# A change to a kernel

A Trainium2 kernel in raw Bass. Each change is traced through the code before it is run; then its result is given, and at the end why.

## The inputs

From the reference program:

~~~python
D_MODEL = 1024
BATCH = 1
SEQ = 256
DEPTH = 4
N_MIXERS = 3
N_A_LAYERS = (DEPTH + 2) // 3
N_B_LAYERS = (DEPTH + 1) // 3
N_C_LAYERS = DEPTH // 3
RMS_EPS = 1e-6
CONV_W = 3
NA_HEAD_DIM = 64
NA_HEADS = D_MODEL // NA_HEAD_DIM
GRID_W = 64
NA_MAX_ROWS = 8
NA_COLS = 16
NA_QCOLS = 16
NA_SPAN = NA_QCOLS + NA_COLS
HYENA_ORDER = 2
HYENA_BANDS = 16
HYENA_EMB = 1 + 2 * HYENA_BANDS
HYENA_FILTER_HIDDEN = 64
HYENA_DECAY_TARGET = 1e-2
HYENA_FAST_DECAY = 0.3
HYENA_SLOW_DECAY = 1.5
FFN_HIDDEN = ((8 * D_MODEL + 3 * 256 - 1) // (3 * 256)) * 256
DEPTH_2 = 1
N_META = 16
CHUNK = 128
META_PAD = (-N_META) % CHUNK
RET_HEADS = 8
RET_DK = 64
RET_DV = 128
RET_QK_W = RET_HEADS * RET_DK
RET_V_W = RET_HEADS * RET_DV
MLA_HEADS = 8
MLA_Q_RANK = 384
MLA_KV_RANK = 256
MLA_NOPE = 64
MLA_ROPE = 32
MLA_DV = 64
MLA_QK = MLA_NOPE + MLA_ROPE
D_FF = ((-(-8 * D_MODEL // 3) + 255) // 256) * 256
ROPE_BASE = 10000.0
GN_EPS = 1e-5
D_IN = int(sum(SPLIT_SIZES))
def setup_inputs(seed=0):
    out = dict(first_inputs(seed))
    for name, value in second_inputs(seed + 1).items():
        if name != "x":
            out[name + "_2"] = value
    return out
def setup_inputs(seed=0):
    import zlib
    import numpy as np
    out = dict(_drawn_inputs(seed))
    spreads = {}
    factors = {'b_q_norm_g': 8.0,
     'b_k_norm_g': 8.0,
     'b_rpb': 8.0,
     'c_short_b': 7.004,
     'c_f_b1': 8.0,
     'c_f_b2': 8.0,
     'c_f_freq': 8.0,
     'norm_mix_w_2': 8.0,
     'ret_gn_w_2': 8.0,
     'mla_q_norm_w_2': 8.0,
     'mla_kv_norm_w_2': 8.0,
     'norm_ffn_w_2': 7.53}
    for name, (base, spread) in spreads.items():
        noise = np.random.default_rng([zlib.crc32(name.encode()), seed]).standard_normal(out[name].shape)
        drawn = base * np.exp(spread * noise) if base else spread * noise
        out[name] = __import__('jax').numpy.asarray(drawn.astype(out[name].dtype))
    for name, factor in factors.items():
        out[name] = (out[name] * factor).astype(out[name].dtype)
    return out
~~~

## The kernel

This version passes the check below. Parts that the changes do not touch are left out, as marked.

~~~python
import math
from contextlib import ExitStack
import numpy as np
import concourse.bass as bass
from concourse import mybir
F32 = mybir.dt.float32
F32R = mybir.dt.float32r
ALU = mybir.AluOpType
ACT = mybir.ActivationFunctionType
AXX = mybir.AxisListType.X
P = 128
D = 1024
C = D // P
SEQ, META = 256, 16
L = SEQ + META
# ... lines 16 to 33 left out
def _vec_layout():
    at = 0
    for name, n in (("mix_g", DEPTH * C), ("ffn_g", DEPTH * C), ("a_conv", 2 * 3 * C), ("c_conv", 3 * 24),
                    ("c_bias", 24), ("c_skip", 2 * C), ("mix_w2", C), ("ffn_w2", C), ("final_w", C), ("gn_w", C),
# ... lines 38 to 42 left out
NVEC = _vec_layout()
# ... lines 44 to 50 left out
NCON = _con_layout()
# ... lines 52 to 56 left out
class Phase:
    def __init__(self, name, panels, k, panel0, tile0, bank0, tiles, block0):
        self.name, self.n, self.k, self.p0, self.t0, self.b0 = name, panels, k, panel0, tile0, bank0
# ... lines 60 to 87 left out
YR = {"in0": 0, "in3": C, "mrg": 2 * C}
# ... lines 89 to 93 left out
class Chain:
    def __init__(self, eng, sem):
        self.eng, self.sem, self.n = eng, sem, 0
    def __call__(self, ins):
        self.n = self.n + 1
        ins.then_inc(self.sem, 1)
        self.eng.wait_ge(self.sem, self.n)
def build(nc, a, out):
    ctx = ExitStack()
    def sem(name):
        return ctx.enter_context(nc.semaphore(name))
# ... lines 105 to 115 left out
    x = sb("x", [P, C, L])
    hyx = overlay("hyx", [("ab", [P, 2, 2, HC], F32), ("ut", [P, 2, HC], F32), ("am", [P, 2, HC], F32)])
    mlx = overlay("mlx", [("s", [P, 3, 2, L], F32), ("pt", [P, 2, 3, SEQ], F32)])
    xh = sb("xh", [P, C, L], F32R)
    xl = sb("xl", [P, C, L], F32R)
    vec = sb("vec", [P, NVEC])
    con = sb("con", [P, NCON])
# ... lines 123 to 135 left out
    start = overlay("start", [("conv", [P, 40 * 256], F32), ("filt_in", [EMB, SEQ + P], F32),
                              ("filt_w2", [FHID, P], F32), ("filt_x", [P, SEQ], F32)])
    filt_in, filt_w2, filt_x = start["filt_in"], start["filt_w2"], start["filt_x"]
    ffn = overlay("ffn", [("hh", [P, FC, L], F32R), ("hl", [P, FC, L], F32R)])
    Y = [("yh", [P, C, L], F32R), ("yl", [P, C, L], F32R)]
    cm = overlay("conv", Y + [("c", [P, C, SEQ], F32), ("cv", [P, C, SEQ], F32), ("cu", [P, 2, SEQ + 2], F32)])
# ... lines 142 to 156 left out
    RETY = [("retyh", [P, C, L], F32R), ("retyl", [P, C, L], F32R)]
# ... lines 158 to 164 left out
        return t[:].rearrange("p a b -> p (a b)")[:, 0:MH * MDV]
    mla_vt = [flat(silu), flat(square), flat(gate)]
    latent_sq = [silu[:, 0, :], silu[:, 1, :], square[:, 0, :], square[:, 1, :], gate[:, 0, :]]
    latent_rr = [sumsq, root]
    uv = [rt["t"][:, 4 * i:4 * i + 2, :].rearrange("p a b -> p (a b)")[:, 0:MH * MDV] for i in range(2)]
    ml = overlay("mla", ML0 + [("c", [P, 6, L], F32), ("kr", [P, 2, L], F32),
                               ("q", [P, 2, SEQ], F32), ("pad", [P, 8 * L - 2 * SEQ], F32),
                               ("res", [P, C, SEQ], F32), ("qraw", [P, SEQ], F32), ("k", [P, 2, L], F32),
                               ("mx", [P, 3, 2], F32), ("sm", [P, 3, 2], F32), ("rs", [P, 3, 2], F32),
                               ("pad2", [P, RH * SEQ - SEQ - 2 * L - 18], F32), ("g", [P, 16, SEQ], F32),
                               ("uq", [P, 3, MH * MQK], F32), ("uk", [P, 2, MH * NOPE], F32),
                               ("pad3", [P, SEQ + RH * RW + 6 * SEQ + 3 * D - 16 * SEQ - 3 * MH * MQK - 2 * MH * NOPE],
                                F32), ("tab", [P, NMTAB], F32)]) | mlx
    def filter_parts(n):
        return [hy["H"][:, 1, 2 * p:2 * p + 2, :] if n == 0 else hy["ab"][:, p] for p in range(2)]
    def magnitudes(n):
        return hy["frY"][:, 0:2, :] if n == 0 else hy["am"][:]
    def spectrum_bank(n, i):
        return bank[(0, 1, 2, 0, 2)[i] + (0 if n else 4)]
    def back_bank(u, j):
        return bank[j + (4 if u == 3 else 0)]
    def sum_bank(n):
        return bank[3 if n else 7]
    pair = gate[:].rearrange("p a b -> p (a b)")[:, 0:HC]
    middle = square[:].rearrange("p a b -> p (a b)")[0:1, 0:HC]
    mg = overlay("mrg", ML0 + [("yh2", [P, C, L], F32R), ("yl2", [P, C, L], F32R), ("r", [P, C, SEQ], F32)])
    def v(name, m=0):
        return vec[:, bass.ds(VEC[name] + m, 1)]
    def k_(name, n, rows=P):
        return con[0:rows, CON[name]:CON[name] + n]
    ident, ones = k_("ident", P), k_("ones", P)
    A = slice(META, L)
    B = slice(0, L)
    Q = slice(0, SEQ)
    def roped_cols(i):
        return A if i < 4 else B
    def latent_cols(g):
# ... lines 202 to 207 stand in the diff
    x_hi, x_lo = sem("x_hi"), sem("x_lo")
    norm_total, root_ready, rinv_ready = sem("norm_total"), sem("root_ready"), sem("rinv_ready")
    squared, sum_added = sem("squared"), sem("sum_added")
    gate_silu, hid_ready, hid_hi, hid_lo = sem("gate_silu"), sem("hid_ready"), sem("hid_hi"), sem("hid_lo")
    y_ready, y_hi, y_lo = sem("y_ready"), sem("y_hi"), sem("y_lo")
    dve_chain, act_chain, pool_chain = sem("dve_chain"), sem("act_chain"), sem("pool_chain")
    eps_set = sem("eps_set")
    filt_ps, filt_arg, filt_sin = sem("filt_ps"), sem("filt_arg"), sem("filt_sin")
    bias_loaded, bias_masked = sem("bias_loaded"), sem("bias_masked")
    na = {s: sem(f"na_{s}") for s in ("loaded", "squared", "sums", "k_root", "k_inv", "spread", "k_ready", "q_root",
                                      "q_ready", "vps", "vt", "scores", "biased", "exp", "p", "turned", "pt", "out")}
    hs = {s: sem(f"hy_{s}") for s in ("tables", "filter_in", "ws", "F", "ab", "abs", "am", "norm", "inv", "Hps", "even",
                                      "middle", "wings", "H", "turned", "ut", "U", "Y", "back", "z")}
    re = {s: sem(f"ret_{s}") for s in ("loaded", "tab", "lg", "e", "E", "silu", "rot", "roped", "vps", "vt", "scores",
                                       "sd", "yps", "squared", "yc", "vps2", "var", "rr")}
    ms = {s: sem(f"mla_{s}") for s in ("loaded", "tab", "uv", "squared", "sums", "ln", "mean", "rr", "normed", "krot", "kr", "vps", "vt",
                                       "qps", "qraw", "rot", "q", "kps", "k", "scores", "max", "exp", "p",
                                       "turned", "pt", "out")}
    gate_on = sem("gate_on")
    first_squares = sem("first_squares")
    conv_in, first_tap = sem("conv_in"), sem("first_tap")
    out_ready, stored = sem("out_ready"), sem("stored")
    SUMS = C + 1
    block = ctx.enter_context(nc.Block())
    ATT_V = [(PH["in1"].b0 + 16) % 4, (PH["in1"].b0 + 17) % 4]
    ATT_O = [(PH["in1"].b0 + 18) % 4, (PH["in1"].b0 + 19) % 4]
    GATE = PH["in_gate"]
    RET_Y = [bank[(GATE.b0 + 2) % 4], bank[(GATE.b0 + 3) % 4]]
    def gate_place(j):
        if j == 15:
            return 5, GATE.t0 + j + 4
        return (GATE.b0 + j % 2) % 4, GATE.t0 + j + (1 if j < 2 else 3)
    def unit_heads(u):
        return [4 * (u // 2) + u % 2 + 2 * i for i in range(2)]
    def by_column(ap):
        return ap.rearrange("p (c r) -> p r c", r=GRID_ROWS)
    def by_row(ap):
        return ap.rearrange("p (r c) -> p r c", r=GRID_ROWS)
    def tiles_out(ph):
# ... lines 247 to 258 stand in the diff
                p = ph.p0 + first + j + 4 * i
                slot = (ph.p0 + first + j) % RING
                if ph.p0 + first >= RING:
                    sp.wait_ge(panel_lo, p - RING + 1)
                sp.dma_start(raw[:, slot, 0:width], src[ph.block0 + first + j + 4 * i]).then_inc(loaded[slot], 16)
            if n >= 8:
                with sp.Fori(0, n // 4) as i:
                    for j in range(4):
                        one(i, j)
                for j in range(n % 4):
                    one(n // 4, j)
            else:
                for j in range(n):
                    one(0, j)
        def filter_inputs(n):
            half, order = n % 2, n // 2
            for r in range(2):
                sp.dma_start(hy["w3"][FHID * r:FHID * r + FHID, :, :],
                             a["filt_w3"][:, 2 * order:2 * order + 2, half * HC:(half + 1) * HC])\
                    .then_inc(hs["filter_in"], 16)
            sp.dma_start(hy["decay"][:], a["decay"][:, :, half * HC:(half + 1) * HC])\
                .then_inc(hs["filter_in"], 16)
# ... lines 281 to 287 stand in the diff
                sp.dma_start(at["tab"][:], a["att_tab"]).then_inc(na["loaded"], 16)
                for q in range(4):
                    panels(ph, 8 + 4 * q, 4)
                    sp.dma_start(at["bias"][:, 2 * q:2 * q + 2], a["bias"][:, 2 * q:2 * q + 2]).then_inc(bias_loaded, 16)
                panels(ph, 24, ph.n - 24)
            elif name == "in2":
                panels(ph, 0, 8)
                sp.wait_ge(panel_used, ph.p0)
                sp.dma_start(hy["fdft"][:], a["fdft"]).then_inc(hs["tables"], 16)
                sp.dma_start(hy["idft"][:], a["idft"]).then_inc(hs["tables"], 16)
                sp.dma_start(hy["hdft"][:], a["hdft"]).then_inc(hs["tables"], 16)
                filter_inputs(0)
                panels(ph, 8, 16)
            elif name == "out2":
                for n in range(1, 4):
                    if n == 2:
                        panels(ph, 0, 4)
                    sp.wait_ge(hs["ab"], 2 * n)
                    sp.wait_ge(hs["ws"], n)
                    filter_inputs(n)
                panels(ph, 4, 4)
            elif name == f"down{DEPTH - 1}":
                sp.wait_ge(panel_used, PH[f"up{DEPTH - 1}"].p0)
                sp.dma_start(rx["rel"][:], a["ret_rel"]).then_inc(re["loaded"], 16)
                sp.dma_start(rx["dec"][:], a["decays"].broadcast_to([P, 2, RH])).then_inc(re["loaded"], 16)
                sp.dma_start(rt["tab"][:], a["ret_tab"]).then_inc(re["tab"], 16)
                panels(ph, 0, ph.n)
            elif name == "in_gate":
                panels(ph, 0, 4)
                sp.wait_ge(re["vps"], 8)
                sp.wait_ge(re["roped"], 8)
                sp.dma_start(ml["tab"][:], a["mla_tab"]).then_inc(ms["tab"], 16)
                panels(ph, 4, 4)
                panels(ph, 8, 3)
                sp.wait_ge(re["scores"], 2)
                for i in range(2):
                    sp.dma_start(uv[i], a["uv"][:, i, :]).then_inc(ms["uv"], 16)
                panels(ph, 11, 5)
                sp.wait_ge(re["yps"], RH)
                sp.wait_ge(re["sd"], RH)
                sp.dma_start(ml["uq"][:], a["uq"]).then_inc(ms["loaded"], 16)
                sp.dma_start(ml["uk"][:], a["uk"]).then_inc(ms["loaded"], 16)
            else:
                panels(ph, 0, ph.n)
        for m in range(C):
            sp.wait_ge(out_ready, m + 1)
            sp.dma_start(out[:, m, :], x[:, m, A]).then_inc(stored, 16)
        sp.wait_ge(stored, 16 * C)
    @block.tensor
    def _(pe):
        def panel(ph, i, j, hi, lo, cols, ready, place=None):
# ... lines 339 to 357 left out
                        pe.wait_ge(ready[0], ready[1] + k + 1)
                    wc = slice(w * P, (w + 1) * P)
                    first = k == 0
                    last = k == (FC - 1 if ph.k == K11 else len(ks) - 1)
                    pe.matmul(ps, whi[:, slot, wc], hi[:, k, cols], start=first, stop=False)
                    pe.matmul(ps, whi[:, slot, wc], lo[:, k, cols], start=False, stop=False)
                    mm = pe.matmul(ps, wlo[:, slot, wc], hi[:, k, cols], start=False, stop=last)
                    w += 1
            mm.then_inc(panel_used, 1)
        def first_panels(ph, hi, lo, cols, ready, norm, norm_cols):
            for j in range(2):
                pe.wait_ge(panel_lo, ph.p0 + j + 1)
                pe.wait_ge(bank_free, ph.t0 + j + 1)
            for k in range(K8):
                if k == 4 and norm:
                    total(norm, norm_cols)
                pe.wait_ge(ready[0], ready[1] + k + 1)
                for j in range(2):
                    slot = (ph.p0 + j) % RING
                    ps = bank[(ph.b0 + j) % 4][:, 0:cols.stop - cols.start]
                    wc = slice(k * P, (k + 1) * P)
                    pe.matmul(ps, whi[:, slot, wc], hi[:, k, cols], start=k == 0, stop=False)
                    pe.matmul(ps, whi[:, slot, wc], lo[:, k, cols], start=False, stop=False)
                    mm = pe.matmul(ps, wlo[:, slot, wc], hi[:, k, cols], start=False, stop=k == K8 - 1)
                    if k == K8 - 1:
                        mm.then_inc(panel_used, 1)
        def total(norm, cols):
            if norm:
                pe.wait_ge(sum_added, SUMS * norm)
                mm = pe.matmul(bank[7][:, cols], ones, sumsq[:, cols], start=True, stop=True)
            else:
                pe.wait_ge(first_squares, 1)
                for k in range(C):
                    mm = pe.matmul(bank[7][:, cols], ones, cm["cv"][:, k, :], start=k == 0, stop=k == C - 1)
            mm.then_inc(norm_total, 1)
        def product(name, hi, lo, cols, ready, norm=None):
            ph = PH[name]
# ... lines 395 to 402 stand in the diff
                    for j in range(4):
                        panel(ph, i, j, hi, lo, cols, ready)
            else:
                for i in range(first, rounds):
                    for j in range(4):
                        panel(ph, i, j, hi, lo, cols, ready)
            for j in range(ph.n % 4):
                panel(ph, rounds, j, hi, lo, cols, None)
        def filter_layer(layer):
            if layer == 0:
                pe.wait_ge(filt_loaded, 32)
                w, y = filt_in[:, SEQ:SEQ + P], filt_in[:, 0:SEQ]
            else:
                pe.wait_ge(filt_sin, 1)
                w, y = filt_w2[:], filt_hid[0:FHID, :]
            pe.matmul(bank[6][:, 0:SEQ], w, y, start=True, stop=True).then_inc(filt_ps, 1)
        def attention(norm):
            ph = PH["in1"]
            def tab(name, at0, n, rows=P):
                return at["tab"][0:rows, ATAB[name] + at0:ATAB[name] + at0 + n]
            def head_sums(m):
                pe.wait_ge(na["squared"], m + 1)
                if m < 8:
                    pe.matmul(bank[4][0:NH, 0:SEQ], tab("kind", NH * m, NH), at["sq"][:, m % 4, :], start=m == 0,
                              stop=m == 7).then_inc(na["sums"], 1)
                else:
                    for r in range(2):
                        mm = pe.matmul(bank[5][:, NH * r + 2 * (m - 8):NH * r + 2 * (m - 8) + 2],
                                       at["sq"][:, m % 4, r * P:(r + 1) * P], tab("pair", 0, 2), start=True, stop=True)
                    mm.then_inc(na["sums"], 1)
            def spread(m):
                if m == 0:
                    pe.wait_ge(na["k_inv"], 1)
                if m >= 4:
                    pe.wait_ge(na["k_ready"], 2 * (m // 2) - 2)
                pe.matmul(bank[6 + m // 2 % 2][:, SEQ * (m % 2):SEQ * (m % 2) + SEQ], tab("spread", P * m, P, NH),
                          at["kr"][:], start=True, stop=True).then_inc(na["spread"], 1)
# ... lines 440 to 486 left out
            first_panels(ph, xh, xl, A, (x_lo, C * norm), norm, A)
# ... lines 488 to 509 left out
        def hyena(norm):
# ... lines 511 to 550 left out
            def out_slices(ks):
                po = PH["out2"]
                for k in ks:
                    pe.wait_ge(y_lo, YBASE["in2"] + k + 1)
                    for j in range(3):
# ... lines 556 to 563 left out
                        mm = pe.matmul(ps, wlo[:, slot, wc], hy["yh"][:, k, A], start=False, stop=k == C - 1)
                        if k == C - 1:
                            mm.then_inc(panel_used, 1)
            ph = PH["in2"]
            first_panels(ph, xh, xl, A, (x_lo, C * norm), norm, A)
# ... lines 569 to 614 left out
            out_slices(range(HJ, C))
            for j in range(3, 8):
                panel(PH["out2"], j // 4, j % 4, hy["yh"], hy["yl"], A, None)
        def retention_in(norm):
            ph = PH["in_ret"]
            first_panels(ph, xh, xl, A, (x_lo, C * norm), norm, B)
# ... lines 621 to 703 left out
        def latent():
# ... lines 705 to 721 left out
            for t in range(MH + 4):
# ... lines 723 to 732 left out
                if 2 <= t < 10:
                    if t == 2:
                        pe.wait_ge(y_lo, YBASE["ret"] + C)
# ... lines 736 to 739 left out
                    if h:
                        pe.wait_ge(ms["q"], h)
                    pe.matmul(bank[1][0:MQK, Q], rot, ml["qraw"][0:MQK, :], start=True,
                              stop=True).then_inc(ms["rot"], 1)
                    for i in range(2):
                        mm = pe.matmul(bank[0][0:NOPE, B], ml["uk"][:, i, h * NOPE:(h + 1) * NOPE],
                                       latents[:, 3 + i, :], start=i == 0, stop=i == 1)
                    mm.then_inc(ms["kps"], 1)
                h = t - 4
                if 0 <= h < MH:
                    pe.wait_ge(ms["pt"], h + 1)
                    if h >= 2 and h % 2 == 0:
                        pe.wait_ge(y_lo, YBASE["mla"] + h // 2)
                    rows = slice(MDV * (h % 2), MDV * (h % 2) + MDV)
                    for r, (t0, tn) in enumerate(JT):
                        mm = pe.matmul(bank[2][rows, Q], mla_vt[r][0:tn, h * MDV:(h + 1) * MDV],
                                       ml["pt"][0:tn, h % 2, r, :], start=r == 0, stop=r == 2)
                    mm.then_inc(ms["out"], 1)
                h = t - 1
                if 0 <= h < MH:
                    pe.wait_ge(ms["q"], h + 1)
                    pe.wait_ge(ms["k"], h + 1)
                    if h:
                        pe.wait_ge(ms["exp"], h)
                    for r, (t0, tn) in enumerate(QT):
                        mm = pe.matmul(bank[3 + r][0:tn, B], ml["q"][0:MQK, h % 2, t0:t0 + tn],
                                       ml["k"][0:MQK, h % 2, :], start=True, stop=True)
                    mm.then_inc(ms["scores"], 1)
                h = t - 3
                if 0 <= h < MH:
                    pe.wait_ge(ms["p"], h + 1)
                    if h:
                        pe.wait_ge(ms["pt"], h)
                    for r, (t0, tn) in enumerate(JT):
                        for q, (q0, qn) in enumerate(QT):
                            o = q0 + (SEQ if r == 2 else 0)
                            mm = pe.transpose(bank[6 + r % 2][0:tn, o:o + qn], ml["s"][0:qn, h % 3, q, t0:t0 + tn],
# ... lines 777 to 785 stand in the diff
                attention(norm)
            elif kind == "hyena":
                hyena(norm)
            else:
                product(f"in{layer}", xh, xl, A, (x_lo, C * norm), norm)
            if layer == 0:
                filter_layer(1)
            norm += 1
            bufs = {"conv": cm, "attention": at, "hyena": hy}[kind]
            if kind != "hyena":
                product(f"out{layer}", bufs["yh"], bufs["yl"], A, (y_lo, YBASE[f"in{layer}"]))
            product(f"up{layer}", xh, xl, A, (x_lo, C * norm), norm)
            norm += 1
            product(f"down{layer}", ffn["hh"], ffn["hl"], A, (hid_lo, FC * layer))
        retention_in(norm)
        norm += 1
        retention()
        latent()
        product("mla_out", ml["yh"], ml["yl"], A, None)
        product("w_o", mg["yh2"], mg["yl2"], A, (y_lo, YBASE["mrg"]))
        product("up4", xh, xl, A, (x_lo, C * norm), norm)
        norm += 1
        product("down4", ffn["hh"], ffn["hl"], A, (hid_lo, FC * DEPTH))
        total(norm, A)
        assert norm + 1 == NORMS
    def steps(eng, ph, first, n, step, chain=None, per=0, ahead=4, loop=True):
        crossing = first + n == ph.n and ph.next_k != ph.k
        rounds = n // 4 - (1 if crossing else 0)
        def one(i, j, split):
            step(i, j, split)
        if rounds > 1 and loop:
            start = chain.n if chain else 0
            with eng.Fori(0, rounds) as i:
                if chain:
                    chain.n = start + i * per
                for j in range(4):
                    one(i, j, ph.k)
# ... lines 823 to 834 left out
    def _(act):
# ... lines 836 to 847 left out
        def only_split(ph, first=0, n=None):
# ... lines 849 to 851 left out
        def residual_split(ph, gain, norm, cols):
            half = ph.k == K11
            def step(i, j, k):
                m = j // 2 + 2 * i if half else j + 4 * i
                if not half or j % 2:
# ... lines 857 to 860 left out
                    nc.scalar.activation(square[:, (j // 2 if half else j) % 2, cols], x[:, m, cols],
                                         ACT.Square).then_inc(squared, 1)
                split_hi(ph, 0, i, j, k)
            steps(act, ph, 0, ph.n, step, loop=gain is not None)
        def conv_tap(name, m):
            base = VEC["c_conv"] if name == "in2" else VEC["a_conv"] + (int(name[2:]) // 3) * 3 * C
            return vec[:, bass.ds(base + m, 1)]
        def first_taps(ph, first, n):
            def step(i, j, k):
# ... lines 870 to 874 left out
                else:
                    act.wait_ge(conv_in, TAPS[ph.name] - (24 if ph.name == "in3" else 0) + j + 1 + 4 * i)
                    src, dst, bias = cm["cu"][:, j % 2, 0:SEQ], cm["cv"][:, m, :], 0.0
# ... lines 878 to 901 left out
        def attention():
            ph = PH["in1"]
            def square(m):
# ... lines 905 to 907 left out
                nc.scalar.activation(at["sq"][:, m % 4, :], at["qkv"][:, m, :], ACT.Square,
# ... lines 909 to 1002 left out
        def retention():
            act.wait_ge(bank_free, tiles_out(PH["in_ret"]))
            act.wait_ge(re["E"], RH)
            for i in range(8):
# ... lines 1007 to 1013 left out
                if 2 <= i < 7:
                    c, cols = i - 2, latent_cols(0 if i - 2 < QR // P else 1)
                    act.wait_ge(bank_free, PH["in_mla"].t0 + c + 5)
                    nc.scalar.activation(latent_sq[c][:, cols], latents[:, c, A if c < QR // P else B],
                                         ACT.Square).then_inc(ms["squared"], 1)
# ... lines 1019 to 1028 left out
            for g in range(RH // 2):
                split_hi(GATE, 0, 0, 3 * g, K8)
                split_hi(GATE, 0, 0, 3 * g + 1, K8)
                for h in (2 * g, 2 * g + 1):
# ... lines 1033 to 1035 left out
                    nc.scalar.activation(gate[:, h % 2, Q], RET_Y[h % 2][:, Q], ACT.Square).then_inc(re["squared"], 1)
# ... lines 1037 to 1047 left out
        def latent():
# ... lines 1049 to 1061 left out
            act.wait_ge(bank_free, GATE.t0 + 8 + 4)
            nc.scalar.activation(g8, g8, ACT.Sigmoid).then_inc(gate_on, 1)
            for t in range(MH + 3):
                h = t
                if h < MH:
                    act.wait_ge(ms["qps"], h + 1)
                    if h:
                        act.wait_ge(ms["q"], h)
                    nc.scalar.copy(ml["qraw"][0:MQK, :], bank[0][0:MQK, Q]).then_inc(ms["qraw"], 1)
                    act.wait_ge(ms["kps"], h + 1)
                    if h >= 2:
                        act.wait_ge(ms["scores"], h - 1)
                    nc.scalar.copy(ml["k"][NOPE:MQK, h % 2, :], keys_roped[NOPE:MQK, 0, :])
                    nc.scalar.copy(ml["k"][0:NOPE, h % 2, :], bank[0][0:NOPE, B]).then_inc(ms["k"], 1)
                h = t - 3
                if 0 <= h < MH:
                    act.wait_ge(ms["turned"], h + 1)
                    if h >= 2:
                        act.wait_ge(ms["out"], h - 1)
                    nc.scalar.copy(ml["pt"][:, h % 2, 0, :], bank[6][:, Q])
                    nc.scalar.copy(ml["pt"][0:JT[2][1], h % 2, 2, :], bank[6][0:JT[2][1], SEQ:2 * SEQ])
                    nc.scalar.copy(ml["pt"][:, h % 2, 1, :], bank[7][:, Q]).then_inc(ms["pt"], 1)
                h = t - 1
                if 0 <= h < MH:
                    act.wait_ge(ms["max"], h + 1)
                    if h >= 3:
                        act.wait_ge(ms["turned"], h - 2)
                    for r, (t0, tn) in enumerate(QT):
                        e = nc.scalar.activation(ml["s"][0:tn, h % 3, r, :], bank[3 + r][0:tn, B], ACT.Exp,
                                                 bias=ml["mx"][0:tn, h % 3, r:r + 1], scale=MQK ** -0.5,
                                                 accum_out=ml["sm"][0:tn, h % 3, r:r + 1])
                    e.then_inc(ms["exp"], 1)
                if t == 0:
                    split_hi(GATE, 0, 0, 15, K8)
                if 2 <= t < 10:
                    split_hi(PH["ret_out"], 0, 0, t - 2, K8)
            g8 = gate_rows[:, 8:16, :]
# ... lines 1099 to 1112 stand in the diff
            norm_root(norm, A)
            norm += 1
            if kind == "conv":
                only_split(ph, 0, 8)
                if layer == 0:
                    filter_sine(0)
                first_taps(ph, 8, 8)
                y_high(ph, 16, 8, cm["yh"], A, YR[f"in{layer}"])
                if layer == 0:
                    filter_sine(1)
            elif kind == "attention":
                attention()
            else:
                hyena()
            residual_split(PH[f"out{layer}"], ("ffn_g", layer * C), norm, A)
            norm_root(norm, A)
            norm += 1
            gates(PH[f"up{layer}"], layer, A)
            last = layer == DEPTH - 1
            residual_split(PH[f"down{layer}"], ("mix_w2", 0) if last else ("mix_g", (layer + 1) * C), norm,
                           B if last else A)
        norm_root(norm, B)
        norm += 1
        retention_in()
        retention()
        latent()
        ph_mo = PH["mla_out"]
        for j in range(4):
            for u in range(2):
                m = 2 * j + u
                act.wait_ge(y_ready, YR["mrg"] + m + 1)
                nc.scalar.copy(mg["yh2"][:, m, A], hid[:, u, Q]).then_inc(y_hi, 1)
            split_hi(ph_mo, 0, 0, j, K8)
        residual_split(PH["w_o"], ("ffn_w2", 0), norm, A)
        norm_root(norm, A)
        norm += 1
        gates(PH["up4"], DEPTH, A)
        residual_split(PH["down4"], None, norm, A)
        norm_root(norm, A)
# ... lines 1152 to 1158 stand in the diff
            bias = at["bias"][:].rearrange("p u (i r) k -> p (u i) (r k)", i=2)
            mask = at["tab"][:, ATAB["mask"]:ATAB["mask"] + 2 * P]
            for h in range(NH):
                pool.wait_ge(panel_lo, PH["up0"].p0 + 26 + h)
                nc.gpsimd.tensor_tensor(bias[:, h], bias[:, h], mask, ALU.add).then_inc(bias_masked, 1)
        mask_bias()
    def dve_steps(*args):
        steps(nc.vector, *args, ahead=3)
    @block.vector
    def _(dve):
        link = Chain(dve, dve_chain)
        V = nc.vector
        def split_lo(ph, first, i, j, k):
            if k is None:
                return
            p = ph.p0 + first + j + 3
            dve.wait_ge(panel_hi, p + 1 + 4 * i)
            V.tensor_tensor(wlo[:, p % RING, 0:k * P], raw[:, p % RING, 0:k * P],
                            whi[:, p % RING, 0:k * P].bitcast(F32), ALU.subtract).then_inc(panel_lo, 1)
        def norm_inv(norm, cols):
            dve.wait_ge(root_ready, norm + 1)
            V.tensor_scalar(mean_sq[:, cols], bank[7][:, cols], 1.0 / D, EPS, ALU.mult, ALU.add)
            link(V.reciprocal(rinv[:, cols], root[:, cols]))
            link(V.scalar_tensor_tensor(out=newton[:, cols], in0=mean_sq[:, cols], scalar=-0.5, in1=rinv[:, cols],
                                        op0=ALU.mult, op1=ALU.mult))
            link(V.tensor_tensor(newton[:, cols], newton[:, cols], rinv[:, cols], ALU.mult))
            V.scalar_tensor_tensor(out=rinv[:, cols], in0=newton[:, cols], scalar=1.5, in1=rinv[:, cols],
                                   op0=ALU.add, op1=ALU.mult).then_inc(rinv_ready, 1)
            dve.wait_ge(rinv_ready, norm + 1)
        def x_low(m, gain, cols, norm):
            dve.wait_ge(x_hi, C * norm + m + 1)
            V.scalar_tensor_tensor(out=xl[:, m, cols], in0=x[:, m, cols], scalar=gain,
                                   in1=xh[:, m, cols].bitcast(F32), op0=ALU.mult,
                                   op1=ALU.subtract).then_inc(x_lo, 1)
        def residual(ph, gain, cols, norm, next_cols):
            w = slice(0, cols.stop - cols.start)
            V.memset(sumsq[:], 0.0).then_inc(sum_added, 1)
            def step(i, j, k):
# ... lines 1197 to 1204 left out
                if not half or j % 2:
                    if gain is not None:
                        x_low(m, v(gain[0], gain[1] + m), next_cols, norm)
                    dve.wait_ge(squared, C * (norm - 1) + m + 1)
# ... lines 1209 to 1212 left out
        def scaled(ph, first, n, dst, keep=None):
# ... lines 1214 to 1226 left out
        def feed_forward(ph, index, cols):
            w = slice(0, cols.stop - cols.start)
            g0 = index * FC
# ... lines 1230 to 1251 left out
        def short_conv(layer):
            ph, ai = PH[f"in{layer}"], layer // 3
            link(V.memset(cm["cu"][:], 0.0))
            dve_steps(ph, 0, 8, scaled(ph, 0, 8, lambda j, m: cm["c"][:, m, :]))
            if layer == 0:
                filter_argument(0)
            def conv_step(i, j, k):
                m = j + 4 * i
                cu, cv = cm["cu"][:, j % 2], cm["cv"][:, m, :]
                w = VEC["a_conv"] + ai * 3 * C
# ... lines 1262 to 1265 left out
                V.tensor_tensor(cu[:, 1:SEQ + 1], up[:, j % 2, 0:SEQ], cm["c"][:, m, :], ALU.mult).then_inc(conv_in, 1)
                split_lo(ph, 8, i, j, k)
                dve.wait_ge(first_tap, TAPS[ph.name] + j + 1 + 4 * i)
                for t in (1, 2):
                    link(V.scalar_tensor_tensor(out=cv, in0=cu[:, t:t + SEQ], scalar=vec[:, bass.ds(w + t * C + m, 1)],
                                                in1=cv, op0=ALU.mult, op1=ALU.add))
            dve_steps(ph, 8, 8, conv_step, link, 8)
            ready0, y0 = YR[f"in{layer}"], YBASE[f"in{layer}"]
            def step(i, j, k):
# ... lines 1275 to 1279 left out
                V.tensor_tensor(hid[:, j % 2, 0:SEQ], up[:, j % 2, 0:SEQ], cm["cv"][:, m, :],
# ... lines 1281 to 1283 left out
                V.tensor_tensor(cm["yl"][:, m, A], hid[:, j % 2, 0:SEQ], cm["yh"][:, m, A].bitcast(F32),
                                ALU.subtract).then_inc(y_lo, 1)
            dve_steps(ph, 16, 8, step)
        def y_from_bank(bufs, c, ps, cols, y0, order=lambda ap: ap):
# ... lines 1288 to 1369 left out
        def hyena():
            ph = PH["in2"]
            link(V.memset(hy["rawz"][:], 0.0))
            def conv_step(i, j, k):
# ... lines 1374 to 1380 left out
                for t in (1, 2):
                    link(V.scalar_tensor_tensor(out=z, in0=rz[:, t:t + SEQ],
                                                scalar=vec[:, bass.ds(VEC["c_conv"] + t * 24 + m, 1)], in1=z,
                                                op0=ALU.mult, op1=ALU.add))
            dve_steps(ph, 0, 12, conv_step, link, 8)
            def wing_weights(n):
                dve.wait_ge(hs["filter_in"], 48 * (n + 1))
                V.scalar_tensor_tensor(out=pair, in0=hy["w3"][:, 1, :], scalar=con[:, CON["sign"]:CON["sign"] + 1],
# ... lines 1389 to 1430 left out
            for n in range(4):
# ... lines 1432 to 1453 left out
                for j in range(HJ):
# ... lines 1455 to 1457 left out
                    link(V.tensor_scalar(t, z[:, cc, :], v("c_skip", order * C + cc), None, ALU.mult))
# ... lines 1459 to 1572 left out
                if 0 <= h < MH and h % 2:
                    dve.wait_ge(ms["out"], h + 1)
                    y_from_bank(ml, h // 2, bank[2][:, Q], A, YBASE["mla"])
                h = t - 2
                if 0 <= h < MH:
                    dve.wait_ge(ms["exp"], h + 1)
                    link(V.reciprocal(ml["rs"][:, h % 3, :], ml["sm"][:, h % 3, :]))
                    for r, (t0, tn) in enumerate(QT):
                        s = ml["s"][0:tn, h % 3, r, :]
                        e = V.tensor_scalar(s, s, ml["rs"][0:tn, h % 3, r:r + 1], None, ALU.mult)
                    e.then_inc(ms["p"], 1)
                if t == 0:
                    gate_tile(15)
                if 2 <= t < 10:
                    j = t - 2
                    dve.wait_ge(panel_used, ph_ro.p0 + j + 1)
                    dve.wait_ge(gate_on, 1)
                    V.tensor_tensor(mg["r"][:, j, :], bank[5][:, Q], gate_rows[:, j, :], ALU.mult).then_inc(bank_free, 1)
                    split_lo(ph_ro, 0, 0, j, K8)
                h = t
                if h < MH:
                    q = ml["q"][0:MQK, h % 2, :]
                    dve.wait_ge(ms["qraw"], h + 1)
                    if h >= 2:
                        dve.wait_ge(ms["scores"], h - 1)
                    V.tensor_tensor(q, ml["qraw"][0:MQK, :], cos[:, A], ALU.mult)
                    dve.wait_ge(ms["rot"], h + 1)
                    link(V.tensor_tensor(up[0:MQK, 0, Q], bank[1][0:MQK, Q], sin[:, A], ALU.mult))
                    V.tensor_tensor(q, q, up[0:MQK, 0, Q], ALU.add).then_inc(ms["q"], 1)
                h = t - 1
                if 0 <= h < MH:
                    dve.wait_ge(ms["scores"], h + 1)
                    for r in range(2):
                        e = V.tensor_reduce(ml["mx"][:, h % 3, r:r + 1], bank[3 + r][:, B], AXX, ALU.max)
                    link(e)
                    V.tensor_scalar(ml["mx"][:, h % 3, :], ml["mx"][:, h % 3, :], -MQK ** -0.5, None,
                                    ALU.mult).then_inc(ms["max"], 1)
# ... lines 1610 to 1621 stand in the diff
        def filter_argument(layer):
            dve.wait_ge(filt_ps, layer + 1)
            F_, S_ = slice(0, P), slice(0, SEQ)
            arg, turns, r = up[F_, 0, S_], up[F_, 1, S_], filt_x[:]
            bias = v(("f_b1", "f_b2")[layer])[F_, :]
            link(V.tensor_scalar(arg, bank[6][F_, S_], bias, v("f_freq")[F_, :], ALU.add, ALU.mult))
            link(V.tensor_scalar(turns, arg, 1 / (2 * math.pi), ROUND, ALU.mult, ALU.add))
            link(V.tensor_scalar(turns, turns, -ROUND, None, ALU.add))
            link(V.scalar_tensor_tensor(out=arg, in0=turns, scalar=-TWO_PI_HI, in1=arg, op0=ALU.mult, op1=ALU.add))
# ... lines 1631 to 1636 stand in the diff
            norm += 1
            if kind == "conv":
                short_conv(layer)
                if layer == 0:
                    filter_argument(1)
            elif kind == "attention":
                attention()
            else:
                hyena()
            residual(PH[f"out{layer}"], ("ffn_g", layer * C), A, norm, A)
            norm_inv(norm, A)
            norm += 1
            feed_forward(PH[f"up{layer}"], layer, A)
            last = layer == DEPTH - 1
            residual(PH[f"down{layer}"], ("mix_w2", 0) if last else ("mix_g", (layer + 1) * C), A, norm,
                     B if last else A)
        norm_inv(norm, B)
        norm += 1
        retention()
        latent()
        dve.wait_ge(gate_on, 2)
        ph_mo = PH["mla_out"]
        for j in range(4):
            dve.wait_ge(panel_used, ph_mo.p0 + j + 1)
            for u in range(2):
                m = 2 * j + u
                V.tensor_tensor(up[:, u, Q], bank[(ph_mo.b0 + m) % 4][:, Q], gate_rows[:, 8 + m, :],
                                ALU.mult).then_inc(bank_free, 1)
                dve.wait_ge(bank_free, ph_mo.t0 + m + 5)
                V.tensor_tensor(hid[:, u, Q], up[:, u, Q], mg["r"][:, m, :], ALU.add).then_inc(y_ready, 1)
            split_lo(ph_mo, 0, 0, j, K8)
            for u in range(2):
                m = 2 * j + u
                dve.wait_ge(y_hi, YBASE["mrg"] + m + 1)
                V.tensor_tensor(mg["yl2"][:, m, A], hid[:, u, Q], mg["yh2"][:, m, A].bitcast(F32),
                                ALU.subtract).then_inc(y_lo, 1)
        residual(PH["w_o"], ("ffn_w2", 0), A, norm, A)
# ... lines 1674 to 1678 left out
        for m in range(C):
# ... lines 1680 to 1682 left out
def shape_constants():
    f = np.float32
    con = np.zeros((P, NCON), f)
    con[:, CON["ident"]:CON["ident"] + P] = np.eye(P)
    con[:, CON["ones"]:CON["ones"] + P] = 1
    con[:, CON["sign"]] = np.where(np.arange(P) < FHID, 1, -1)
# ... lines 1689 to 1719 left out
    lag = np.arange(RW)[None] + META - SEQ - i[:, None]
# ... lines 1721 to 1750 left out
    return con, att, ret, rel, mla, fdft, hdft, idft, z[steps].T, decay
def lay_out(w):
    cols = lambda t: t.reshape(-1, P).T
# ... lines 1754 to 1788 left out
    vec = np.concatenate([
# ... lines 1790 to 1794 left out
    con, att_tab, ret_tab, ret_rel, mla_tab, fdft, hdft, idft, zT, decay = shape_constants()
# ... lines 1796 to 1802 left out
    return {
        "xT": chunked(w["x"][0].T), "metaT": chunked(w["meta_tokens_2"].T), "vec": vec, "con": con,
        "w8": np.stack(w8), "w11": np.stack(w11), "bias": bias, "att_tab": att_tab,
        "filt_in": np.concatenate([zT, twice(w["c_f_w1"][0])], 1), "filt_w2": twice(w["c_f_w2"][0]),
# ... lines 1807 to 1811 left out
def kernel(**inputs):
# ... lines 1813 to 1818 left out
    out = nc.dram_tensor("out", (P, C, SEQ), F32, kind="ExternalOutput").ap()
# ... lines 1820 to 1822 left out
~~~

## The check

Each version is built for the chip and then run in the instruction-level simulator with its race detector on. The run must end, and the outputs must be finite and agree with the reference within bounds. A version can fail by a data race, a semaphore race, a deadlock, NaN or inf, wrong values, a read of memory that it has not written, or a refusal by the build. The simulator fills memory that was never written with NaN and refuses most reads of bytes that still belong to an earlier tile.

## Change 1, to the kernel above

~~~diff
--- before.py
+++ after.py
@@ -202,6 +202,7 @@
         return Q if g == 0 else B
     loaded = [sem(f"panel_loaded{i}") for i in range(RING)]
     start_loaded = sem("start_loaded")
+    x_loaded, x_rest, con_loaded = sem("x_loaded"), sem("x_rest"), sem("con_loaded")
     filt_loaded = sem("filt_loaded")
     panel_hi, panel_lo, panel_used = sem("panel_hi"), sem("panel_lo"), sem("panel_used")
     bank_free = sem("proj_bank_free")
@@ -247,12 +248,9 @@
         return ph.t0 + ph.tiles + 4
     @block.sync
     def _(sp):
-        sp.dma_start(x[:, :, A], a["xT"]).then_inc(start_loaded, 16)
-        sp.dma_start(x[:, :, 0:META], a["metaT"]).then_inc(start_loaded, 16)
-        sp.dma_start(vec[:], a["vec"]).then_inc(start_loaded, 16)
-        sp.dma_start(con[:], a["con"]).then_inc(start_loaded, 16)
-        sp.dma_start(filt_in[:], a["filt_in"]).then_inc(filt_loaded, 16)
-        sp.dma_start(filt_w2[:], a["filt_w2"]).then_inc(filt_loaded, 16)
+        sp.dma_start(x[:, 0:C // 2, A], a["xT"][:, 0:C // 2]).then_inc(x_loaded, 16)
+        sp.dma_start(vec[:], a["vec"]).then_inc(x_loaded, 16)
+        sp.dma_start(x[:, C // 2:C, A], a["xT"][:, C // 2:C]).then_inc(x_rest, 16)
         def panels(ph, first, n):
             src, width = (a["w8"], K8 * P) if ph.k == K8 else (a["w11"], K11 * P)
             def one(i, j):
@@ -281,7 +279,12 @@
         for name in ORDER:
             ph = PH[name]
             if name == "in0":
-                panels(ph, 0, 4)
+                panels(ph, 0, 2)
+                sp.dma_start(con[:], a["con"]).then_inc(con_loaded, 16)
+                panels(ph, 2, 2)
+                sp.dma_start(filt_in[:], a["filt_in"]).then_inc(filt_loaded, 16)
+                sp.dma_start(filt_w2[:], a["filt_w2"]).then_inc(filt_loaded, 16)
+                sp.dma_start(x[:, :, 0:META], a["metaT"]).then_inc(start_loaded, 16)
                 panels(ph, 4, 20)
             elif name == "up0":
                 panels(ph, 0, 8)
@@ -395,8 +398,13 @@
             rounds, first = ph.n // 4, 0
             if norm is not None:
                 first_panels(ph, hi, lo, cols, ready, norm, cols)
+                if norm == 0:
+                    pe.wait_ge(con_loaded, 16)
+                    total(0, cols)
                 for j in range(2, 4):
                     panel(ph, 0, j, hi, lo, cols, ready)
+                if norm == 0:
+                    filter_layer(0)
                 first = 1
             if rounds - first > 1:
                 with pe.Fori(first, rounds) as i:
@@ -777,9 +785,6 @@
                                               k_("ident", P)[0:qn, 0:qn])
                     mm.then_inc(ms["turned"], 1)
             pe.wait_ge(y_lo, YBASE["mla"] + 4)
-        pe.wait_ge(start_loaded, 64)
-        filter_layer(0)
-        total(0, A)
         norm = 0
         for layer, kind in enumerate(KINDS):
             if kind == "attention":
@@ -1099,14 +1104,17 @@
             act.wait_ge(bank_free, GATE.t0 + 16 + 4)
             nc.scalar.activation(g8, g8, ACT.Sigmoid).then_inc(gate_on, 1)
         act.wait_ge(eps_set, 1)
-        act.wait_ge(start_loaded, 64)
-        nc.scalar.activation(cm["cv"][:], x[:, :, A], ACT.Square).then_inc(first_squares, 1)
         def filter_sine(layer):
             act.wait_ge(filt_arg, layer + 1)
             nc.scalar.activation(filt_hid[:], filt_x[:], ACT.Sin).then_inc(filt_sin, 1)
         for p in range(RING):
             act.wait_ge(loaded[p], 16)
             nc.scalar.copy(whi[:, p, 0:K8 * P], raw[:, p, 0:K8 * P]).then_inc(panel_hi, 1)
+            if p == 1:
+                act.wait_ge(x_loaded, 32)
+                act.wait_ge(x_rest, 16)
+                nc.scalar.activation(cm["cv"][:], x[:, :, A], ACT.Square).then_inc(first_squares, 1)
+        act.wait_ge(start_loaded, 16)
         norm = 0
         for layer, kind in enumerate(KINDS):
             ph = PH[f"in{layer}"]
@@ -1152,7 +1160,7 @@
     @block.gpsimd
     def _(pool):
         link = Chain(pool, pool_chain)
-        pool.wait_ge(start_loaded, 64)
+        pool.wait_ge(con_loaded, 16)
         def mask_bias():
             pool.wait_ge(bias_loaded, 64)
             pool.wait_ge(na["loaded"], 16)
@@ -1610,12 +1618,13 @@
         V.memset(eps[:, 0:1], EPS)
         V.memset(eps[:, 1:2], GN_EPS).then_inc(eps_set, 1)
         V.memset(gate[:, 0, 0:2], 0.0).then_inc(bank_free, 4)
-        dve.wait_ge(start_loaded, 64)
         for m in range(C):
+            if m % (C // 2) == 0:
+                dve.wait_ge(x_rest if m else x_loaded, 16 if m else 32)
             V.tensor_scalar(xh[:, m, A], x[:, m, A], v("mix_g", m), None, ALU.mult).then_inc(x_hi, 1)
             x_low(m, v("mix_g", m), A, 0)
-            if m in (3, 5, 7):
-                p = m // 2 - 1
+            if m in (1, 3, 7):
+                p = (1, 3, 7).index(m)
                 dve.wait_ge(panel_hi, p + 1)
                 V.tensor_tensor(wlo[:, p, 0:K8 * P], raw[:, p, 0:K8 * P], whi[:, p, 0:K8 * P].bitcast(F32),
                                 ALU.subtract).then_inc(panel_lo, 1)
@@ -1631,6 +1640,8 @@
             link(V.scalar_tensor_tensor(out=arg, in0=turns, scalar=-TWO_PI_LO, in1=arg, op0=ALU.mult, op1=ALU.add))
             V.tensor_scalar(r, arg, PI_IN, -PI_IN, ALU.min, ALU.max).then_inc(filt_arg, 1)
             dve.wait_ge(filt_arg, layer + 1)
+        dve.wait_ge(start_loaded, 16)
+        dve.wait_ge(con_loaded, 16)
         norm = 0
         for layer, kind in enumerate(KINDS):
             norm_inv(norm, A)
~~~

### Trace

1. The hunks in order.
   - New semaphores `x_loaded`, `x_rest`, `con_loaded`.
   - SP loads x in two halves with `vec`. `con`, the filter inputs and `metaT` move between the first weight panels.
   - `product` gains `total(0, cols)` and `filter_layer(0)` for `norm == 0`; both leave the PE prologue along with its wait for `start_loaded` 64.
   - The ACT square into `cm["cv"]` moves after panel copy p=1, with new waits. A wait for `start_loaded` 16 follows the copies.
   - Pool waits for `con_loaded` 16.
   - The DVE prologue waits per half of x and forms the low panels 0, 1, 2 at m = 1, 3, 7. It waits for `start_loaded` and `con_loaded` before the layers.

2. Semaphore totals. `x_loaded` receives the first half of x and `vec`: 32, and both waiters ask for 32. `x_rest` gets 16 and is waited at 16. `con_loaded` gets 16, waited at 16. `start_loaded` now gets only `metaT`: 16, waited at 16. `filt_loaded` still gets 32. The Trainium skill's DMA page warns that two DMAs sharing a semaphore may fill each other's partial count. Here the only shared waits ask for the full sum, so no partial count is relied upon. The printed declarations come to about 124 semaphores, under the 256 on the core, of which some are reserved.

3. Shapes. `x[:, 0:C // 2, A]` is [128, 4, 256], and `a["xT"][:, 0:C // 2]` cuts the same dimension of the source that previously filled `x[:, :, A]`. The other half is 4:8. `metaT` writes columns 0:16 and A is 16:272, so the late meta load touches none of the bytes that the square or the DVE prologue reads.

4. SP order. Can it stall before `con` or `metaT`? `panels(ph, 0, 2)` has n=2, so it takes the plain `one(0, j)` path, slots 0 and 1. `panels(ph, 2, 2)` yields slots 2 and 3. The old call covered panels 0 to 3 in one call, and panel 4 already waited for `panel_lo` 1 under `ph.p0 + first >= RING`. The steps' look-ahead of 4 on ACT agrees with RING = 4. No wait stands before `metaT`; the first is at panel 4. Each slot keeps its own `loaded` semaphore. Closed.

5. DVE prologue. m=0 waits `x_loaded` 32, which covers `vec` for `v("mix_g", 0)`. m=1 forms low panel 0 after `panel_hi` 1, m=3 forms panel 1 after `panel_hi` 2. m=4 waits `x_rest` 16. m=7 raises `x_lo` to 8, then waits `panel_hi` 3 for p=2. `(1, 3, 7).index(m)` gives 0, 1, 2, so `panel_lo` ends at 3. The first `split_lo` of the phase takes p = 0+3 = 3, continuing the count.

6. ACT prologue. Copies p=0 and p=1 raise `panel_hi` to 2, then ACT waits on x DMAs only, squares, and goes on to p=2 and p=3. It waits on nothing from DVE or PE after `eps_set`, so DVE's wait for `panel_hi` 3 is always met. `start_loaded` 16 comes from an unblocked DMA.

7. PE order, the likeliest deadlock. `first_panels` waits `panel_lo` 1 and 2, `bank_free` 1 and 2 (the memset gives 4), then `x_lo` 1 to 8; all come from step 5. With norm 0 the inner `if k == 4 and norm` is skipped. Then come `con_loaded` 16, `first_squares` 1, and eight matmuls into bank 7, raising `norm_total` to 1. Panel 2 needs `panel_lo` 3, given at m=7. Panel 3 needs `panel_lo` 4. Who gives it? The first DVE step of `short_conv`, after `norm_inv(0)`, which needs `root_ready`, which follows ACT's `norm_root` and hence `norm_total`. Had the total been after panel 3 this would cycle; it is before it. That DVE step consumes tile 0, which `first_panels` has already finished. The cycle does not form.

8. `filter_layer(0)` after panel 3. It waits `filt_loaded` 32, from DMAs that SP issues before panel 4, and writes bank 6. DVE asks for `filt_ps` 1 in `filter_argument(0)` only after eight tiles. Tiles 4 to 7 come from the PE loop behind the filter matmul, so no wait points backward. `filter_layer(1)` still follows the whole `in0` product and waits `filt_sin` 1. The projection tiles of `in0` use banks 0 to 3, so banks 6 and 7 collide with none of them. Both helpers are defined before `product` is called, and later products have norm 1 or more, or None.

9. Bytes of `cm["cv"]`. In the conv overlay the parts take 2176 + 2176 + 2048 + 2048 + 516 = 8964 words, inside the 10240 words reserved by `start` ahead of `filt_in`. So the late filter DMA does not meet the squares. Does DVE overwrite `cv` while PE totals it? Before the total it has issued only the prologue; its `cu` memset follows `norm_inv(0)`. ACT's first tap into `cv` waits for `conv_in`, raised by DVE after `norm_inv(0)`. That is after `norm_total`, whose last matmul completes last by the PE page's program-order statement. Ordered.

10. Readers of `con`. PE waits before `ones`; DVE waits before the layers; Pool waits at its start. ACT has no direct wait, but any layer work follows `norm_root(0)`, hence `norm_total`, hence PE's `con_loaded` wait. `vec` on ACT is covered by `x_loaded` 32. Pool's printed work reads `at` buffers with their own waits, not x or `vec`. Meta columns on ACT and DVE are covered by `start_loaded` 16. PE reads neither x nor `vec`.

11. Later overlays. SP's loads into the later overlays come in `up0` and after. The moved readers of `cv` and `filt_in` now precede panel 4's `panel_used` increment, so any wait on later panels covers them. Some of those lines are left out, but the move stays inside the first four panels of `in0`.

12. Weighing. No fault stands. The riskiest new access is PE's total reading `cv` and `ones` in the middle of `in0`; `pe.wait_ge(con_loaded, 16)` and the `first_squares` wait close it, and its place before panel 3 avoids the cycle. The arithmetic is unchanged, so the forecast is a pass.

Verdict before the run: it passes the check (chance of passing: 93 in 100).

### Result

The version passed the check.

## Why change 1 passed

A near version failed with a semaphore race:

~~~text
SemaphoreRace: DVE (I-10889) waits for semaphore $105 x_loaded >= 32, which can be met by SP (I-52) (incremented it to 16), SP (I-53) (incremented it to 32) and also by SP (I-53) (incremented it to 32), SP (I-54) (incremented it to 48): on hardware the wait may pass after either.
~~~

From that version to this one:

~~~diff
--- before.py
+++ after.py
@@ -203,5 +203,5 @@
     loaded = [sem(f"panel_loaded{i}") for i in range(RING)]
     start_loaded = sem("start_loaded")
-    x_loaded = sem("x_loaded")
+    x_loaded, x_rest, con_loaded = sem("x_loaded"), sem("x_rest"), sem("con_loaded")
     filt_loaded = sem("filt_loaded")
     panel_hi, panel_lo, panel_used = sem("panel_hi"), sem("panel_lo"), sem("panel_used")
@@ -251,5 +251,5 @@
         sp.dma_start(x[:, 0:C // 2, A], a["xT"][:, 0:C // 2]).then_inc(x_loaded, 16)
         sp.dma_start(vec[:], a["vec"]).then_inc(x_loaded, 16)
-        sp.dma_start(x[:, C // 2:C, A], a["xT"][:, C // 2:C]).then_inc(x_loaded, 16)
+        sp.dma_start(x[:, C // 2:C, A], a["xT"][:, C // 2:C]).then_inc(x_rest, 16)
         def panels(ph, first, n):
             src, width = (a["w8"], K8 * P) if ph.k == K8 else (a["w11"], K11 * P)
@@ -281,5 +281,5 @@
             if name == "in0":
                 panels(ph, 0, 2)
-                sp.dma_start(con[:], a["con"]).then_inc(start_loaded, 16)
+                sp.dma_start(con[:], a["con"]).then_inc(con_loaded, 16)
                 panels(ph, 2, 2)
                 sp.dma_start(filt_in[:], a["filt_in"]).then_inc(filt_loaded, 16)
@@ -400,5 +400,5 @@
                 first_panels(ph, hi, lo, cols, ready, norm, cols)
                 if norm == 0:
-                    pe.wait_ge(start_loaded, 32)
+                    pe.wait_ge(con_loaded, 16)
                     total(0, cols)
                 for j in range(2, 4):
@@ -1112,6 +1112,8 @@
             nc.scalar.copy(whi[:, p, 0:K8 * P], raw[:, p, 0:K8 * P]).then_inc(panel_hi, 1)
             if p == 1:
-                act.wait_ge(x_loaded, 48)
+                act.wait_ge(x_loaded, 32)
+                act.wait_ge(x_rest, 16)
                 nc.scalar.activation(cm["cv"][:], x[:, :, A], ACT.Square).then_inc(first_squares, 1)
+        act.wait_ge(start_loaded, 16)
         norm = 0
         for layer, kind in enumerate(KINDS):
@@ -1159,5 +1161,5 @@
     def _(pool):
         link = Chain(pool, pool_chain)
-        pool.wait_ge(start_loaded, 32)
+        pool.wait_ge(con_loaded, 16)
         def mask_bias():
             pool.wait_ge(bias_loaded, 64)
@@ -1619,5 +1621,5 @@
         for m in range(C):
             if m % (C // 2) == 0:
-                dve.wait_ge(x_loaded, 48 if m else 32)
+                dve.wait_ge(x_rest if m else x_loaded, 16 if m else 32)
             V.tensor_scalar(xh[:, m, A], x[:, m, A], v("mix_g", m), None, ALU.mult).then_inc(x_hi, 1)
             x_low(m, v("mix_g", m), A, 0)
@@ -1639,4 +1641,6 @@
             V.tensor_scalar(r, arg, PI_IN, -PI_IN, ALU.min, ALU.max).then_inc(filt_arg, 1)
             dve.wait_ge(filt_arg, layer + 1)
+        dve.wait_ge(start_loaded, 16)
+        dve.wait_ge(con_loaded, 16)
         norm = 0
         for layer, kind in enumerate(KINDS):
~~~

The easiest place to break was the DVE's early start on half of x. `dve.wait_ge(x_rest if m else x_loaded, 16 if m else 32)` asks `x_loaded` for 32, and only the first half of x and `vec` add to it, 16 each, so 32 is its full total. The second half adds 16 to `x_rest` alone.

In the near version the second half also added to `x_loaded`, for a total of 48, while DVE still waited for 32. The message says that 32 can be met by SP (I-52) and SP (I-53), or with SP (I-54) among the contributors. I-52 to I-54 are the three opening DMAs, the only instructions that add to `x_loaded` in that version. The rule comes from the message and from the Trainium skill's DMA page: engines finish independently, so a partial sum over DMAs in flight does not say which bytes landed.

The near version also had `con` and `metaT` share `start_loaded` with waits for 32. That was a full sum, and its message does not name it. `con_loaded` separates them here, so PE's total waits for `con` alone and `start_loaded` 16 means `metaT`.

The moved total does not deadlock: `total(0, cols)` stands before panel 3, whose low half DVE forms only after `norm_inv(0)`.

On a chip. No chip run of this version is shown, and a pass in the simulator leaves that open.

The trace in hindsight. The forecast was right, and step 2 decided it: "the only shared waits ask for the full sum" holds for `x_loaded` (2 DMAs, 32), `filt_loaded` (32), and the singles `x_rest`, `con_loaded` and `start_loaded` (16 each). Step 7 closed the deadlock risk correctly.

Step 4 rested partly on a guess: RING = 4 is not printed in the code, though `for p in range(RING)` and the look-ahead make it likely. Step 9 took the `start` sizes from the print, 40 * 256 = 10240 words against 8964. Step 11 rested partly on left-out lines, as it said. Step 7's first DVE step and step 10's ACT order through `norm_root` also lean on bodies not printed.

The pass settles, for the simulator, the doubts about banks 6 and 7 and the overlays.

To carry over. When a load is split so that a consumer can start on its first part, check that each wait asks for the full sum of every DMA that adds to that semaphore, except those ordered after the wait or after the increments that the wait counts, and that a later part ordered after neither counts on another one. When a PE step moves between panels, check that no panel ahead of it needs work that depends on its result.
